# A change to a kernel

A Trainium2 kernel in raw Bass. Each change is traced through the code before it is run; then its result is given, and at the end why.

## The inputs

From the reference program:

~~~python
D_MODEL = 1024
BATCH = 1
SEQ = 256
DEPTH = 2
N_CONV_LAYERS = DEPTH // 2
N_ATTN_LAYERS = DEPTH - N_CONV_LAYERS
N_HEADS = 8
HEAD_DIM = D_MODEL // (2 * N_HEADS)
V_HEAD_DIM = 2 * HEAD_DIM
CONV_WIDTH = 31
FFN_CONV_WIDTH = 3
D_FF = ((8 * D_MODEL // 3 + 255) // 256) * 256
N_BUCKETS = 32
MAX_DISTANCE = 128
MAX_EXACT = N_BUCKETS // 2
Q_BLOCK = 128
EPS = 1e-6
N_MIXERS = 2
CHUNK = 64
RMS_EPS = 1e-6
RWKV_HEAD = 64
RWKV_HEADS = D_MODEL // RWKV_HEAD
DECAY_LORA = max(32, int(round(1.8 * D_MODEL ** 0.5 / 32)) * 32)
A_LORA = max(32, int(round(1.8 * D_MODEL ** 0.5 / 32)) * 32)
GATE_LORA = max(32, int(round(0.6 * D_MODEL ** 0.8 / 32)) * 32)
GN_EPS = 64e-5
N_SHIFT_MIX = 6
SGU_BLOCK = 128
D_SGU = D_MODEL
SGU_GROUPS = 8
SGU_GROUP_DIM = D_SGU // SGU_GROUPS
LN_EPS = 1e-5
D_FF_2 = -(-8 * D_MODEL // (3 * 256)) * 256
N_A = (DEPTH + 1) // N_MIXERS + (0 if N_MIXERS == 2 else 0)
N_B = DEPTH // N_MIXERS
_drawn_inputs = setup_inputs
def setup_inputs(seed=0):
    out = dict(first_inputs(seed))
    for name, value in second_inputs(seed + 1).items():
        if name != "x":
            out[name + "_2"] = value
    return out
def setup_inputs(seed=0):
    import zlib
    import numpy as np
    out = dict(_drawn_inputs(seed))
    spreads = {}
    factors = {'cm_b1': 2.966, 'rwkv_gn_b_2': 3.584, 'sgu_b_in_2': 4.847, 'sgu_ln_b_2': 8.0}
    for name, (base, spread) in spreads.items():
        noise = np.random.default_rng([zlib.crc32(name.encode()), seed]).standard_normal(out[name].shape)
        drawn = base * np.exp(spread * noise) if base else spread * noise
        out[name] = __import__('jax').numpy.asarray(drawn.astype(out[name].dtype))
    for name, factor in factors.items():
        out[name] = (out[name] * factor).astype(out[name].dtype)
    return out
~~~

## The kernel

This version passes the check below. Parts that the changes do not touch are left out, as marked.

~~~python
from contextlib import ExitStack
import math
import numpy as np
import concourse.bass as bass
from concourse import mybir
F32 = mybir.dt.float32
F32R = mybir.dt.float32r
ALU = mybir.AluOpType
ACT = mybir.ActivationFunctionType
AX_X = mybir.AxisListType.X
ds = bass.ds
P = 128
D = 1024
T = 256
DC = D // P
DFF = 2816
FC = DFF // P
# ... lines 18 to 21 left out
HEADS = 8
HEAD_DIM = 64
# ... lines 24 to 28 left out
RH = 16
RN = 64
LORA = 64
# ... lines 32 to 34 left out
KT, KT_DOWN = DC, FC // 2
# ... lines 36 to 91 left out
COL = {}
# ... lines 93 to 99 left out
CCOL = {}
_at = 0
for _n, _c in CONSTS:
    CCOL[_n] = _at
    _at += _c
NCONST = _at
TABLES = [("of_taps", 2 * TURNS), ("to_waves", 2 * TURNS), ("from_waves", WT * T)]
for _n, _c in TABLES:
    CCOL[_n] = _at
# ... lines 109 to 111 left out
def constants():
# ... lines 113 to 123 left out
    bucket = np.where(n < 16, n, np.minimum(large, 31)).astype(int)
# ... lines 125 to 145 left out
def program(nc, w8, w11, wmod, par, con, xin, relb, crow, lora_in, lora_out, sgu_ws, sgu_bs, out):
    scratch = nc.dram_tensor("rel_bias_rows", (HEADS, 384), F32, kind="Internal").ap()
    with ExitStack() as ctx:
        used = {}
        def S(name):
            if name not in used:
                used[name] = ctx.enter_context(nc.semaphore(name))
            return used[name]
# ... lines 154 to 167 left out
        X = fixed("X", [P, DC, T])
        par_sb = fixed("par_sb", [P, NPAR])
        con_sb = fixed("con_sb", [P, NCONST])
        root_at = top[0]
        root = fixed("root", [P, 2, T])
        inv = fixed("inv", [P, 2, T])
# ... lines 174 to 193 left out
        OH = at(2, "OH", [P, DC, T], F32R)
# ... lines 195 to 230 left out
        bias = at(11, "bias", [P, HEADS, T], F32R)
# ... lines 232 to 244 left out
        xs = at(9, "xs", [P, DC, T]), at(7, "xs_a", [P, DC, T]), at(8, "xs_g", [P, DC, T])
        l1 = at(10, "l1", [P, DC, 2 * LORA + 2 * P])
        l2 = at(12, "l2", [P, 3, D])
# ... lines 248 to 250 left out
        W_ = at(9, "W_", [P, DC, T])
        A_ = at(7, "A_", [P, DC, T])
        G_ = at(10, "G_", [P, DC, T])
# ... lines 254 to 265 left out
        BLK, NB, MAT = 32, 4, 2 * RH
# ... lines 267 to 273 left out
        VR = nc.alloc_sbuf_tensor_at("VR", [P, 2, D], F32, offset=hi_at)
# ... lines 275 to 294 left out
        ps01, ps23, ps45 = (ctx.enter_context(nc.psum_tensor(n, [P, 1024], F32)) for n in ("ps01", "ps23", "ps45"))
        PS = [x[:, 512 * n:512 * (n + 1)] for x in (ps01, ps23, ps45) for n in range(2)]
# ... lines 297 to 300 left out
        def col(name, n=0):
            return par_sb[:, COL[name] + n:COL[name] + n + 1]
        def cols(name, n, m):
            return par_sb[:, COL[name] + n:COL[name] + n + m]
        def const(name, width=P):
            return con_sb[:, CCOL[name]:CCOL[name] + width]
# ... lines 307 to 312 stand in the diff
        mm_done, evac_done = S("mm_done"), S("evac_done")
        mod_done = S("mod_done")
        par_landed, con_landed, x_landed = S("par_landed"), S("con_landed"), S("x_landed")
        operand_ready = S("operand_ready")
        ready_at, n = {}, 0
        for name in ("conv_up", "conv_down", "ffn0_up", "att_k", "att_q", "att_out", "ffn1_up", "rw_k", "rw_r",
# ... lines 319 to 323 left out
        for k, name in enumerate(("ffn0_down", "ffn1_down", "glu0_down", "glu1_down")):
# ... lines 325 to 356 left out
        FIRST_HEADS, OWN_STEPS = 5, 13
        SPREAD_BANK = 2, 7, 6, 2, 7, 4, 5, 3
        def weighed_at(m):
            return PS[7 if m < OWN_STEPS else 4 + m % 2][:, (m % 2) * P:(m % 2 + 1) * P]
        def head_sums(first, end):
            return PS[7 if end <= FIRST_HEADS else 3][:, T + 4 * first:T + 4 * end]
# ... lines 363 to 368 stand in the diff
                return
            eng.wait_ge(sem, value)
        def bodies(eng, name, body, peel_first=False, peel_last=False, peel_all=False):
            n = COUNT[name] // SLOTS
            if peel_all:
                for i in range(n):
                    body(i, i == n - 1)
                return
            a, b = int(peel_first), n - int(peel_last)
# ... lines 378 to 394 left out
            def add(self, ins):
                ins.then_inc(self.sem, 1)
                self.n += 1
# ... lines 398 to 403 left out
        def _(sp):
            sp.dma_start(cond[0:1], crow).then_inc(S("c_landed"), 16)
            def load_mod(m, s):
                wait(sp, mod_done, slot_free(m, s) if isinstance(m, int) else m)
# ... lines 408 to 412 left out
            def load_unit(name, i, r):
                kt = TILES[name]
                src = w8 if kt == KT else w11
                wait(sp, lo_made, START[name] - 3 + r + 4 * i)
# ... lines 417 to 428 left out
            def lora_weights():
                sp.wait_ge(evac_done, START["rw_k"])
                sp.dma_start(l1[:], lora_in.rearrange("p (c n) -> p c n", c=DC)).then_inc(S("late_landed"), 16)
                sp.dma_start(l2[:], lora_out.rearrange("p (c n) -> p c n", c=3)).then_inc(S("late_landed"), 16)
# ... lines 433 to 439 left out
            for m in range(MOD_START):
                load_mod(m, SLOT_OF[m])
                if m == 1:
                    sp.dma_start(con_sb[:, 0:EARLY], con[:, 0:EARLY]).then_inc(con_landed, 16)
# ... lines 444 to 446 left out
                if m == 9:
                    sp.dma_start(of_taps[:].rearrange("p a f -> p (a f)"),
                                 con[:, CCOL["of_taps"]:CCOL["of_taps"] + 2 * TURNS]).then_inc(S("filter_table"), 16)
# ... lines 450 to 452 left out
            def body(name, i):
                for r in range(SLOTS):
# ... lines 455 to 463 left out
                    if name == "conv_up" and isinstance(i, int) and i == 0 and r == SLOTS - 1:
                        sp.dma_start(tables[:], con[:, CCOL["to_waves"]:NTABLES]).then_inc(S("late_landed"), 16)
# ... lines 466 to 468 left out
            for name in NAMES:
                if name == "conv_down":
                    sp.dma_start(con_sb[:, EARLY:NCONST], con[:, EARLY:NCONST]).then_inc(S("late_landed"), 16)
# ... lines 472 to 484 left out
        def _(pe):
# ... lines 486 to 495 left out
            def to_waves(c):
                pe.wait_ge(S("dft_lo"), u_lo(c))
                wait(pe, S("spectrum_made"), c)
# ... lines 499 to 510 left out
            def from_waves(c):
                pe.wait_ge(S("dft_lo"), p_lo(c))
                wait(pe, S("cv_ready"), c)
# ... lines 514 to 530 left out
            def filter_waves():
# ... lines 532 to 540 left out
                for c in range(DC):
                    wait(pe, S("dft_hi"), c if c >= 2 else 0)
# ... lines 543 to 547 left out
            def two_units(name, oh, ol, fresh, after_chunk, beside):
                start = START[name]
                for r in range(2):
                    pe.wait_ge(lo_made, start + r + 1)
                    if not fresh:
                        wait(pe, evac_done, start + r - 3)
# ... lines 554 to 568 left out
            def layer(name, oh, ol, between=None, peel_first=False, fresh=False, after_chunk=None, beside=0, amid=None,
                      peel_all=False, together=False):
                kt, start = TILES[name], START[name]
                down = kt == KT_DOWN
                def body(i, last):
                    both = together and isinstance(i, int) and i == 0
                    if both:
                        two_units(name, oh, ol, fresh, after_chunk, beside)
                        for r in range(2):
                            if between and start:
                                between(i, r)
                    for r in range(2 if both else 0, SLOTS):
                        u = start + 4 * i + r
                        k0 = kt * (r % 2) if down else 0
                        bank = PS[r - r % 2 if down else r]
                        pe.wait_ge(lo_made, u + 1)
                        if not (fresh and isinstance(i, int) and i == 0):
                            wait(pe, evac_done, u - 3)
                        elif r == 0:
                            pe.wait_ge(evac_done, start)
                        for k in range(kt):
                            if r == 0 or (down and r == 1):
                                pe.wait_ge(S("hidden_split") if down else operand_ready, ready_at[name] + k0 + k + 1)
                            w = slice(k * P, (k + 1) * P)
                            first = k == 0 and (not down or r % 2 == 0)
                            final = k == kt - 1 and (not down or r % 2 == 1)
                            pe.matmul(bank[:, 0:T], lo[:, r, w], oh[:, k0 + k], start=first, stop=False)
                            pe.matmul(bank[:, 0:T], hi[:, r, w], ol[:, k0 + k], start=False, stop=False)
                            ins = pe.matmul(bank[:, 0:T], hi[:, r, w], oh[:, k0 + k], start=False, stop=final)
                            if amid and k == kt // 2 - 1:
                                amid(i, r)
                            if after_chunk and isinstance(i, int) and i == 0 and r < 3:
                                after_chunk(r, k)
                            if beside and isinstance(i, int) and i == 0 and r == 0 and k < kt - 1:
                                keep_busy(1, 7, beside)
                        ins.then_inc(mm_done, 1)
                        if between:
                            between(i, r)
                bodies(pe, name, body, peel_first=together or peel_first, peel_all=peel_all)
# ... lines 608 to 611 left out
            def spread_inverse(key, x):
                pe.wait_ge(S("inverse_made"), INVERSES[key])
                for h in range(2):
                    ins = pe.matmul(SPREAD[:, x * T + h * P:x * T + (h + 1) * P], tok[:, x, 2 + h:3 + h].to_broadcast([P, P]),
                                    ident, start=True, stop=True)
# ... lines 617 to 715 left out
            def scores(n):
# ... lines 717 to 720 left out
                wait(pe, S("att_exp"), 2 * n - 2)
# ... lines 722 to 724 left out
                for c in range(2):
                    rows = slice(HEAD_DIM * c, HEAD_DIM * (c + 1))
# ... lines 727 to 729 left out
            def turn_probs(m):
                pe.wait_ge(S("att_probs"), m + 1)
                wait(pe, S("aT_copied"), m)
# ... lines 733 to 740 left out
            def weigh_values(m):
                pe.wait_ge(S("v_copied"), 2 * (m // 2) + 2)
                pe.wait_ge(S("aT_copied"), m + 1)
                wait(pe, S("o_copied"), m)
# ... lines 745 to 764 left out
            def attend(s):
                if s % 2 == 0 and s >= 6:
                    wait(pe, S("o_copied"), s - 3)
# ... lines 768 to 779 left out
            for u in range(DC):
# ... lines 781 to 783 left out
                wait(pe, S("v_copied"), 2 * u - 2)
# ... lines 785 to 836 left out
            def kk_sum(c):
                pe.wait_ge(S("kksq_ready"), c + 1)
                half_sums(PS[4][0:RH, 0:T], (root, inv)[c % 2][:, 0], c).then_inc(S("kk_summed"), 1)
# ... lines 840 to 842 left out
            layer("rw_k", OH, OL, kk_sums, beside=P, together=True)
# ... lines 844 to 846 left out
            for k in range(DC):
                for j in range(2):
                    pe.wait_ge(S("xs_ready"), DC * j + k + 1)
                    ins = pe.matmul(PS[j][LORA * j:LORA * (j + 1), 0:T], l1[:, k, LORA * j:LORA * (j + 1)], xs[j][:, k],
                                    start=(k == 0), stop=(k == DC - 1))
                    if k == DC - 1:
# ... lines 853 to 885 stand in the diff
                for odd in range(2):
                    wait(pe, S("dg_made"), 4 * half_of + 2 * odd)
                    for q in range(4):
                        for j in range(NB):
                            for tb, b in ((0, 2 * half_of + odd), (1, 2 * half_of + 1 - odd)):
                                rows, c, blk = rows_of(b), 4 * half_of + q, slice(BLK * j, BLK * (j + 1))
                                ins = pe.matmul(PS[4 + tb][blk, (4 * b + q) * BLK:(4 * b + q + 1) * BLK],
                                                Bt_[rows, c, tb * P + BLK * j:tb * P + BLK * (j + 1)],
                                                AR[rows, c, tb, 0, blk], start=True, stop=True)
                                if (q, j) == (3, NB - 1):
                                    ins.then_inc(S("dg_made"), 1)
            def decayed_products(tb, g):
                wait(pe, S("at_copied"), 4 * tb + g)
# ... lines 899 to 925 left out
            for g in range(8):
                wait(pe, S("rwt_copied"), g - 3)
# ... lines 928 to 933 left out
            def gram(tb, g, qs, even_k, odd_k, even_b, odd_b):
                to = (g, even_k, even_b), (g + 1, odd_k, odd_b)
                for q in qs:
                    n = q - qs[0]
                    for b, pk, pb in to:
                        rows, tok, c = rows_of(b), slice(tb * P, (tb + 1) * P), 4 * (b // 2) + q
                        pe.matmul(PS[pk[n // 2]][:, (n % 2) * T:(n % 2 + 1) * T], Kt_[rows, c, tok],
                                  AR[rows, c, tb].rearrange("p a t -> p (a t)"), start=True, stop=True)
                    for b, pk, pb in to:
                        rows, tok, c = rows_of(b), slice(tb * P, (tb + 1) * P), 4 * (b // 2) + q
# ... lines 944 to 999 left out
            def z_part(k):
# ... lines 1001 to 1004 left out
                for b in (g, g + 1):
                    for q in range(4):
                        v = VR[:, tb, head(b, q) * RN:(head(b, q) + 1) * RN]
                        dst = bank_of(k)[:, (4 * (b % 2) + q) * RN:(4 * (b % 2) + q + 1) * RN]
# ... lines 1009 to 1110 left out
            for c in range(DC):
                wait(pe, S("gn_scaled"), c // 2 - 2)
# ... lines 1113 to 1143 left out
            def spatial(g):
                wait(pe, S("sgu_used"), g - 3)
# ... lines 1146 to 1157 left out
        def _(act):
            def weights_hi(name, i, r, kt):
                u = START[name] + 4 * i + r + LEAD
                s = (r + LEAD) % SLOTS
                act.wait_ge(raw_landed[s], 16 * (START[name] // 4 + (r + LEAD) // SLOTS + 1) + 16 * i)
                wait(act, mm_done, u - 3)
                act.activation(hi[:, s, 0:kt * P], raw[:, s, 0:kt * P], ACT.Copy).then_inc(hi_made, 1)
# ... lines 1165 to 1167 left out
            def layer(name, evacuate, peel_first=False, hold=False, peel_all=False, made=0, third=False):
                start, kt, nxt = START[name], TILES[name], next_tiles(name)
                def body(i, last):
                    for r in range(SLOTS):
                        if isinstance(i, int) and i == 0 and r < made:
                            pass
                        elif not (last and r >= LEAD):
                            weights_hi(name, i, r, kt)
                        elif nxt and not hold:
                            weights_hi(name, i, r, nxt)
                        if third and last and r == SLOTS - 1:
                            weights_hi(name, i, SLOTS, nxt)
                        evacuate(i, r, start + 4 * i + r)
                bodies(act, name, body, peel_first=peel_first or start == 0 or made > 0, peel_last=(nxt != kt or start == 0 or third),
                       peel_all=peel_all)
            def copy_out(dst, func=ACT.Copy, b=None, scale=1.0):
                def evacuate(i, r, u):
                    act.wait_ge(mm_done, u + 1)
                    c = 4 * i + r
                    o = dst[:].rearrange("p c t -> p (c t)")[:, ds(T * c, T)]
                    if b is None:
                        ins = act.activation(o, PS[r][:, 0:T], func, scale=scale)
                    else:
                        ins = act.activation(o, PS[r][:, 0:T], func, bias=par_sb[:, ds(COL[b[0]] + b[1] + c, 1)])
                    ins.then_inc(evac_done, 1)
# ... lines 1193 to 1199 stand in the diff
                    if down and r % 2 == 0:
                        return
                    act.wait_ge(mm_done, u + 1)
                    c = 2 * i + r // 2 if down else 4 * i + r
                    src = PS[r - 1 if down else r][:, 0:T]
                    if biased:
                        act.activation(flatSQ[:, ds(T * c, T)], src, ACT.Square, bias=par_sb[:, ds(COL["cm_b2"] + c, 1)]
                                       ).then_inc(S("ysq_ready"), 1)
                        act.activation(flatY[:, ds(T * c, T)], src, ACT.Identity, scale=gain(c), bias=bgain[:, ds(c, 1)]
                                       ).then_inc(evac_done, 1)
                    else:
                        act.activation(flatSQ[:, ds(T * c, T)], src, ACT.Square).then_inc(S("ysq_ready"), 1)
                        act.activation(flatY[:, ds(T * c, T)], src, ACT.Copy, scale=gain(c)
# ... lines 1213 to 1218 left out
            def take_root(dst, sums, mean, e, summed, count, done):
                act.wait_ge(summed, count)
                act.activation(dst, sums, ACT.Sqrt, scale=mean, bias=e).then_inc(done, 1)
            def scaled_hi(n, gain):
                for c in range(0, DC, 2):
                    for k in (c, c + 1):
                        wait_x(act, n - 1, k)
                        act.activation(OH[:, k], X[:, k], ACT.Copy, scale=gain(k)).then_inc(S("oh_ready"), 1)
# ... lines 1227 to 1253 left out
            def conv_ffn_up(name, l):
                def evacuate(i, r, u):
# ... lines 1256 to 1260 left out
                    wait(act, S("prod_made"), pair - 1)
                    act.activation(tmp[:, kind, q], PS[r][:, 0:T], ACT.Identity, scale=flatpar[:, ds(w, 1)],
                                   bias=flatpar[:, ds(b, 1)]).then_inc(S("tap2_made"), 1)
# ... lines 1264 to 1286 left out
            act.activation(tapsT[0:TAPS].rearrange("p c n -> p (c n)"), ps01[0:TAPS], ACT.Copy).then_inc(S("dft_hi"), 1)
            act.preload_act_table(ACT.Sigmoid)
            for c in range(DC):
                act.wait_ge(S("dft_summed"), SUMMED["filter", c])
                both = (ps01 if c % 2 else ps23)[:].rearrange("p (a n) -> p a n", a=2)[:, :, 0:TURNS]
                act.activation(filters[:, c], both, ACT.Copy).then_inc(S("dft_hi"), 1)
                if c in (1, 2):
                    act.wait_ge(raw_landed[c - 1], 16)
                    act.activation(hi[:, c - 1, 0:KT * P], raw[:, c - 1, 0:KT * P], ACT.Copy).then_inc(hi_made, 1)
            norm(0, [(OH, 0, 0)])
            def gated_hi(c):
# ... lines 1298 to 1300 left out
                act.activation(utH[:, c % 2].rearrange("p h n -> p (h n)"), PS[4][:, 0:T], ACT.Copy).then_inc(S("dft_hi"), 1)
# ... lines 1302 to 1307 left out
            def conv_out(c):
                act.wait_ge(S("dft_summed"), SUMMED["from", c])
                act.activation(cv[:, c], PS[7][:, 0:T], ACT.Identity, bias=col("cm_dwb", c)).then_inc(S("cv_ready"), 1)
            def conv_up(i, r, u):
# ... lines 1312 to 1319 left out
                wait(act, evac_done, START["conv_up"] + 4 * i + r - 3)
                act.activation(tmp[:, 0, r // 2], PS[r][:, 0:T], ACT.Sigmoid,
                               bias=par_sb[:, ds(COL["cm_b1"] + DC + c, 1)]).then_inc(S("glu_gate"), 1)
                if c == 0:
                    act.wait_ge(S("late_landed"), 32)
                    act.activation(dH[:].rearrange("p h f -> p (h f)"), tables[:, 0:2 * TURNS], ACT.Copy).then_inc(S("dft_hi"), 1)
                if c == 1:
                    act.activation(cH[:].rearrange("p k t -> p (k t)"), tables[:, 2 * TURNS:], ACT.Copy).then_inc(S("dft_hi"), 1)
# ... lines 1328 to 1341 left out
            for c in range(DC + 1):
                if c < DC:
                    act.wait_ge(S("cv_scaled"), c + 1)
                    act.activation(Y[:, c], cv[:, c], ACT.Silu, bias=col("cm_ln_b", c)).then_inc(S("cv_silu"), 1)
                if c:
                    act.wait_ge(S("cv_silu"), c)
                    act.activation(OH[:, c - 1], Y[:, c - 1], ACT.Copy).then_inc(S("oh_ready"), 1)
# ... lines 1349 to 1357 left out
            def query_hi(c):
                act.wait_ge(S("ht_ready"), 2 * DC + c + 1)
                act.activation(PH[:, c], HT[:, c], ACT.Identity, bias=mods[:, 48 + c:49 + c]).then_inc(S("oh_ready"), 1)
# ... lines 1361 to 1371 left out
            def queries_and_biases(i, r, u):
                queries_out(i, r, u)
                if 4 * i + r == 1:
                    act.wait_ge(S("lam_sum"), 1)
                    act.activation(small[:, 4:6], PS[7][:, 0:2], ACT.Exp).then_inc(S("lam_exp"), 1)
                if 4 * i + r == 2:
                    act.wait_ge(S("bias_landed"), 16)
                    act.wait_ge(operand_ready, ready_at["att_q"] + DC)
                    act.activation(identR[:], ident, ACT.Copy).then_inc(S("bias_hi"), 1)
                    act.activation(bias[:], biasrev[:, :, ::-1], ACT.Copy, scale=-1.0).then_inc(S("bias_hi"), 1)
            layer("att_q", queries_and_biases, peel_all=True)
            NA = 2 * HEADS
            def exponents(n):
# ... lines 1385 to 1387 left out
                wait(act, S("att_probs"), n - 1)
                for c in range(2):
                    act.activation(pr[:, s, c, 0:nk], banks[c][:, T - nk:T], ACT.Exp, scale=-1.0,
                                   bias=small[:, 8 + 2 * s + c:9 + 2 * s + c],
                                   accum_out=small[:, 12 + 2 * s + c:13 + 2 * s + c]).then_inc(S("att_exp"), 1)
            def turned_probs(m):
                nk = P * (m % 2 + 1)
                act.wait_ge(S("aT_done"), m + 1)
                wait(act, S("pv_done"), m - 3)
                act.activation(aT[:, m % 4, 0:nk], PS[6][:, (m % 2) * P:(m % 2) * P + nk], ACT.Copy).then_inc(S("aT_copied"), 1)
            def head_out(m):
# ... lines 1399 to 1402 left out
                if m % 2:
                    act.wait_ge(S("o_copied"), m + 1)
                    wait(act, S("ostat_done"), h - 1)
# ... lines 1406 to 1410 left out
            def head_hi(c):
                act.wait_ge(S("o_normed"), c + 1)
                act.activation(OH[:, c], O[:, c], ACT.Copy).then_inc(S("oh_ready"), 1)
# ... lines 1414 to 1442 left out
            def mixed_hi(n, dst, chunks):
                for c in chunks:
                    act.wait_ge(S("xt_ready"), DC * n + c + 1)
                    act.activation(dst[:, c], xt[:, c % 4], ACT.Copy).then_inc(S("xh_ready"), 1)
            mixed_hi(0, OH, range(DC))
            def keys_out(i, r, u):
                k = 4 * i + r
                act.wait_ge(mm_done, u + 1)
                wait(act, S("kk_summed"), k - 1)
                act.activation((root, inv)[k % 2][:, 0], PS[r][:, 0:T], ACT.Square, scale=col("k_k", k)
                               ).then_inc(S("kksq_ready"), 1)
                act.activation(K_[:, k], PS[r][:, 0:T], ACT.Copy).then_inc(evac_done, 1)
# ... lines 1455 to 1484 stand in the diff
                    for g in (2 * k, 2 * k + 1):
                        act.wait_ge(S("cum_ready"), g + 1)
                        act.activation(E1[:, 4 * g:4 * g + 4], cum[:, 4 * g:4 * g + 4], ACT.Exp, scale=-KAPPA
                                       ).then_inc(S("e1_ready"), 1)
                        act.wait_ge(S("e1_ready"), g + 1)
                        act.activation(E2[:, 4 * g:4 * g + 4], cum[:, 4 * g:4 * g + 4], ACT.Exp, scale=KAPPA
                                       ).then_inc(S("e2_ready"), 1)
                copy_out(R_)(i, r, u)
                if k in (5, 6):
                    act.wait_ge(S("abt_made"), 2 * (k - 4))
# ... lines 1495 to 1501 stand in the diff
                act.wait_ge(S("at_done"), n + 1)
                act.activation(flat(AT[:, 4 * n:4 * n + 4]), PS[6 + n % 2][:, :], ACT.Copy).then_inc(S("at_copied"), 1)
            def values_out(i, r, u):
                k = 4 * i + r
                if k == 0:
                    act.wait_ge(S("k_scaled"), 4)
# ... lines 1508 to 1511 left out
            layer("rw_v", values_out, peel_first=True, hold=True)
            for g in range(8):
                act.wait_ge(S("rwt_done"), g + 1)
                dst = (VR if g < 4 else Btok)[:, (g % 4) // 2, (g % 2) * 512:(g % 2 + 1) * 512]
                act.activation(dst, PS[g % 4][:, :], ACT.Copy).then_inc(S("rwt_copied"), 1)
            def blocks_of(bank, rows, width):
                return bank[rows, :].rearrange("p (n w) -> p n w", w=width)
            def place_diagonal(b):
                rows = slice(BLK * b, BLK * (b + 1))
                act.activation(TT[rows, :, rows], TTd[rows], ACT.Copy).then_inc(S("diag_placed"), 1)
            act.wait_ge(S("tm_made"), 1)
            act.activation(Tm[BLK:2 * BLK, :, BLK:], Tm[BLK:2 * BLK, :, 0:BLK], ACT.Copy).then_inc(S("level_by_act"), 1)
# ... lines 1524 to 1558 left out
            def y_copy(k):
                tb, g = PAIRS[k]
                act.wait_ge(S("yc_done"), k + 1)
                act.activation(Yc[:, 2 * g:2 * g + 4, tb * P:(tb + 1) * P],
                               bank_of(k)[:, :].rearrange("p (q t) -> p q t", q=4), ACT.Copy).then_inc(S("yc_copied"), 1)
# ... lines 1564 to 1568 left out
            for c in range(4):
                act.activation(G2[:, c], G_[:, c], ACT.Copy, scale=col("gn_w", c)).then_inc(S("g_scaled"), 1)
            z_copy(2)
            for c in range(4, DC):
                act.activation(G2[:, c], G_[:, c], ACT.Copy, scale=col("gn_w", c)).then_inc(S("g_scaled"), 1)
# ... lines 1574 to 1591 left out
            for p in range(DC // 2):
                act.wait_ge(S("yg_ready"), p + 1)
                act.activation(OH[:, 2 * p:2 * p + 2], Yc[:, 2 * p:2 * p + 2], ACT.Copy).then_inc(S("oh_ready"), 2)
# ... lines 1595 to 1615 left out
            def gate_norm(i, r, u):
# ... lines 1617 to 1624 left out
                if k in (4, 5):
                    for c in range(4 * (k - 4), 4 * (k - 4) + 4):
                        act.wait_ge(S("v_scaled"), c + 1)
                        act.activation(Vs_[:, c], Vs_[:, c], ACT.Identity, bias=col("sgu_ln_b", c)).then_inc(S("vn_ready"), 1)
                if k == 6:
                    for g in range(4):
                        act.wait_ge(S("turned"), g + 3)
                        act.activation(VNT[:, g // 2, 4 * (g % 2):4 * (g % 2) + 4].rearrange("p g c -> p (g c)"),
                                       PS[4 + g][:, :], ACT.Copy).then_inc(S("turned_copied"), 1)
            layer("sgu_u", gate_norm, peel_first=True, peel_all=True, third=True)
            for c in range(DC):
                act.wait_ge(S("us_ready"), c + 1)
                act.activation(OH[:, c], Us_[:, c], ACT.Copy).then_inc(S("oh_ready"), 1)
# ... lines 1638 to 1645 left out
        def _(dve):
            chain = Chain(dve, S("dve_chain"))
# ... lines 1648 to 1660 left out
            def layer(name, evacuate=None, peel_all=False, peel_first=False, hold=False, ahead=None, made=0, last_riders=True, third=False, results_first=False):
                start, kt, nxt = START[name], TILES[name], next_tiles(name)
                def body(i, last):
                    for r in range(SLOTS):
                        if ahead:
                            ahead(i, r)
                        if evacuate and results_first:
                            evacuate(i, r, start + 4 * i + r)
                        if isinstance(i, int) and i == 0 and r < made:
                            pass
                        elif not (last and r >= LEAD):
                            weights_lo(name, i, r, kt)
                        elif nxt and not hold:
                            weights_lo(name, i, r, nxt)
                        if third and last and r == SLOTS - 1:
                            weights_lo(name, i, SLOTS, nxt)
                        if evacuate and not results_first:
                            evacuate(i, r, start + 4 * i + r)
                        for m, s, landed in riders(name, i, r) if last_riders or not (last and r == SLOTS - 1) else ():
                            mod_unit(m, s, landed)
                if peel_all:
                    for i in range(COUNT[name] // SLOTS):
                        body(i, i == COUNT[name] // SLOTS - 1)
                else:
                    bodies(dve, name, body, peel_first=peel_first or made > 0, peel_last=(nxt != kt or third))
# ... lines 1686 to 1699 left out
                def add(c, m=2):
                    dve.wait_ge(S("y_scaled"), DC * n + c + m)
                    dve.tensor_tensor(X[:, c:c + m], X[:, c:c + m], Y[:, c:c + m], ALU.add).then_inc(S("x_added"), m)
# ... lines 1703 to 1872 left out
            def rows_out(i, r, u):
                if 4 * i + r == 2:
                    dve.wait_ge(S("rows_done"), 1)
                    dve.tensor_tensor(xt[0:HEADS].rearrange("p a t -> p (a t)")[:, 0:384], PS[7][0:HEADS, 0:384],
                                      con_sb[0:HEADS, CCOL["future"]:CCOL["future"] + 384], ALU.add).then_inc(S("bias_rows"), 1)
# ... lines 1878 to 1884 left out
            def product(q, pair, a, b):
                dve.wait_ge(S("silu_made"), pair + 1)
                wait(dve, S("hidden_split"), pair - 1)
# ... lines 1888 to 1905 left out
            def glu_up(name, n):
                def evacuate(i, r, u):
# ... lines 1908 to 1914 left out
                    dve.tensor_tensor(tmp[:, 0, q], PS[r - 1][:, 0:T], inv[:, 1], ALU.mult).then_inc(S("gate_scaled"), 1)
                    dve.tensor_tensor(tmp[:, 1, q], PS[r][:, 0:T], inv[:, 1], ALU.mult).then_inc(evac_done, 2)
# ... lines 1917 to 1929 left out
            def key_out(k):
                dve.wait_ge(mm_done, START["att_k"] + k + 1)
                dve.tensor_tensor(K[:, k], PS[k % 4][:, 0:T], inv[:, 1], ALU.mult).then_inc(evac_done, 1)
# ... lines 1933 to 1968 left out
            def value_out(c):
                dve.wait_ge(mm_done, START["att_v"] + c + 1)
                wait(dve, S("v_turned"), c - 1)
# ... lines 1972 to 1977 left out
            def lowest(n):
                s, nk = n % 2, P * (n % 2 + 1)
                wait(dve, S("att_exp"), 2 * n - 2)
# ... lines 1981 to 1984 left out
            def probabilities(m):
# ... lines 1986 to 1988 left out
                wait(dve, S("aT_done"), m - 1)
# ... lines 1990 to 2039 left out
            def mixed(dst, j, c, sem):
                stt(out=dst, in0=XX[:, c], scalar=col("mix", DC * j + c), in1=H[:, c, 1:], op0=ALU.mult, op1=ALU.add
                    ).then_inc(sem, 1)
            def mixed_xt(j, n, c):
                wait(dve, operand_ready, ready_at["rw_k"] + DC * n + c - 3)
# ... lines 2045 to 2049 left out
            for p in range(DC // 2 + 1):
# ... lines 2051 to 2063 left out
                if p:
                    for k in (c - 2, c - 1):
                        mixed_lo(0, OH, OL, k)
            def low_rank_inputs(i, r, u):
                k = 4 * i + r
                if k < 4:
                    for c in range(4 * (k % 2), 4 * (k % 2) + 4):
                        mixed(xs[k // 2][:, c], 3 + k // 2, c, S("xs_ready"))
                else:
                    p = 2 * (k - 4)
                    for c in (p, p + 1):
                        mixed_xt(0, 1, c)
                    if p:
# ... lines 2077 to 2082 stand in the diff
                    mixed_lo(1, RH2, RL2, DC - 2 + c)
            dve.wait_ge(mm_done, START["rw_r"])
            for c in range(DC + 2):
                if c < DC:
                    mixed_xt(2, 2, c)
                if c >= 2:
                    mixed_lo(2, OH, OL, c - 2)
            chain.add(dve.memset(cum[:, :, 0:1], 0.0))
# ... lines 2091 to 2097 stand in the diff
            chain.link(dve.tensor_copy(mid[:, 0], cum[:, :, P // 2]))
            for g in range(4):
                js = slice(4 * g, 4 * g + 4)
                dve.tensor_tensor(cum[:, js], cum[:, js], mid[:, 0, js].unsqueeze(2).to_broadcast([P, 4, P + 1]), ALU.subtract
                                  ).then_inc(S("cum_ready"), 1)
            dve.wait_ge(S("stage_root"), 4)
            chain.link(dve.tensor_scalar(inv[0:RH, 1], inv[0:RH, 1], 1e-12, None, ALU.max))
            dve.reciprocal(inv[0:RH, 1], inv[0:RH, 1]).then_inc(S("kkinv_ready"), 1)
            chain.add(stt(out=centre, in0=heads_ones, scalar=-1 / RN, in1=ident, op0=ALU.mult, op1=ALU.add))
            def flat_blocks(x, p):
                return x[:, 2 * p:2 * p + 2].rearrange("p c (b t) -> p (c b) t", b=2)
            def key_direction(c):
                dve.wait_ge(S("kk_spread"), c + 1)
                stt(out=KK[:, c], in0=K_[:, c], scalar=col("k_k", c), in1=PS[5 + c % 3][:, 0:T], op0=ALU.mult, op1=ALU.mult
# ... lines 2112 to 2127 left out
            def key_parts(i, r, u):
# ... lines 2129 to 2147 left out
                if k >= 6:
                    dve.wait_ge(S("key_scale"), 4 * (k - 5))
                    for p in (2 * k - 12, 2 * k - 11):
                        two = slice(2 * p, 2 * p + 2)
                        dve.tensor_tensor(K_[:, two], K_[:, two], A_[:, two], ALU.mult).then_inc(S("k_scaled"), 1)
# ... lines 2153 to 2188 left out
            def gram_masks(k, b):
                dve.wait_ge(S("gram_done"), 2 * k + b % 2 + 3)
                wait(dve, S("yc_done"), k - 1)
# ... lines 2192 to 2205 left out
            def state_out(k):
# ... lines 2207 to 2209 left out
                for b in (g, g + 1):
                    rows, first = rows_of(b), head(b, 0)
# ... lines 2212 to 2218 left out
            def level_copy(to, bank, rows, width):
                dve.tensor_copy(to, blocks_of(bank, rows, width)).then_inc(S("level_by_dve"), 1)
# ... lines 2221 to 2270 left out
            dve.wait_ge(S("stage_root"), 5)
            dve.reciprocal(products[0:RH], root[0:RH, 0]).then_inc(S("gninv_ready"), 1)
# ... lines 2273 to 2467 left out
~~~

## The check

Each version is built for the chip and then run in the instruction-level simulator with its race detector on. The run must end, and the outputs must be finite and agree with the reference within bounds. A version can fail by a data race, a semaphore race, a deadlock, NaN or inf, wrong values, a read of memory that it has not written, or a refusal by the build. The simulator fills memory that was never written with NaN and refuses most reads of bytes that still belong to an earlier tile.

## Change 1, to the kernel above

~~~diff
--- before.py
+++ after.py
@@ -307,6 +307,8 @@
         eps, ln_eps, gn_eps = (con_sb[:, CCOL["eps"] + n:CCOL["eps"] + n + 1] for n in range(3))
         ident, ones, heads_ones = const("ident"), const("ones"), const("heads")
         centre = const("bucket")
+        REST = 32
+        fold = con_sb[:, CCOL["bucket"] + P:CCOL["bucket"] + P + REST]
         raw_landed = [S(f"raw_landed{s}") for s in range(SLOTS)]
         mod_landed = [S(f"mod_landed{s}") for s in range(EARLY_SLOTS)]
         hi_made, lo_made = S("hi_made"), S("lo_made")
@@ -363,6 +365,8 @@
         PAIRS = [(tb, g) for tb in range(2) for g in (0, 2)]
         TOKEN_HALVES = slice(0, RN), slice(RN, P)
         HALVES = [(0, BLK), (2 * BLK, 3 * BLK)]
+        PAIR_AT = [max(3 * c - 1, 0) for c in range(DC)]
+        GATE_AT = [3 * c + 4 for c in range(DC - 1)] + [3 * DC - 1]
         block = ctx.enter_context(nc.Block())
         def wait(eng, sem, value):
             if isinstance(value, int) and value <= 0:
@@ -853,33 +857,51 @@
                         ins.then_inc(S("lora1_done"), 1)
             kk_sum(DC - 1)
             pe.wait_ge(evac_done, START["rw_r"])
-            for j in range(2):
-                for k in range(DC):
-                    pe.wait_ge(S("xs_ready"), 2 * DC + k + 1)
-                    ins = pe.matmul(PS[2 + j][:, 0:T], l1[:, k, 2 * LORA + P * j:2 * LORA + P * (j + 1)], xs[2][:, k],
-                                    start=(k == 0), stop=(k == DC - 1))
-                ins.then_inc(S("lora1_done"), 1)
-            for j in range(3 * DC):
-                bank = PS[5 + j % 3]
-                wait(pe, S("lora2_used"), j - 2)
-                if j < 2 * DC:
-                    c, b = j // 2, j % 2
+            def gate_rest(k):
+                rows = slice(REST * (k % 4), REST * (k % 4 + 1))
+                return pe.matmul(PS[3][rows, 0:T], l1[:, k, 2 * LORA + P:2 * LORA + P + REST], xs[2][:, k], start=(k < 4), stop=(k >= 4))
+            for k in range(DC):
+                pe.wait_ge(S("xs_ready"), 2 * DC + k + 1)
+                ins = pe.matmul(PS[2][:, 0:T], l1[:, k, 2 * LORA:2 * LORA + P], xs[2][:, k], start=(k == 0), stop=(k == DC - 1))
+                if k == DC - 1:
+                    ins.then_inc(S("lora1_done"), 1)
+                if k % 4 == 3:
+                    for m in range(k - 3, k + 1):
+                        ins = gate_rest(m)
+            ins.then_inc(S("lora1_done"), 1)
+            def second_factors(c):
+                for b in range(2):
                     rows = slice(LORA * b, LORA * (b + 1))
+                    if c >= 2:
+                        pe.wait_ge(S("lora2_used"), PAIR_AT[c - 2] + b + 1)
                     pe.wait_ge(S("lora1_used"), b + 1)
-                    ins = pe.matmul(bank[:, 0:T], l2[rows, 0, c * P:(c + 1) * P], root[rows, 0], start=True, stop=True)
-                else:
-                    c = j - 2 * DC
-                    pe.wait_ge(S("lora1_used"), 4)
-                    pe.matmul(bank[:, 0:T], l2[:, 1, c * P:(c + 1) * P], root[:, 1], start=True, stop=False)
-                    ins = pe.matmul(bank[:, 0:T], l2[:, 2, c * P:(c + 1) * P], inv[:, 0], start=False, stop=True)
-                ins.then_inc(S("lora2_done"), 1)
+                    pe.matmul(PS[b if c % 2 else 5 + b][:, 0:T], l2[rows, 0, c * P:(c + 1) * P], root[rows, 0],
+                              start=True, stop=True).then_inc(S("lora2_done"), 1)
+            def gate_factors(c):
+                if c >= 2:
+                    pe.wait_ge(S("lora2_used"), GATE_AT[c - 2] + 1)
+                pe.wait_ge(S("lora1_used"), 5)
+                dst = PS[2 if c % 2 else 7][:, 0:T]
+                pe.matmul(dst, l2[:, 1, c * P:(c + 1) * P], root[:, 1], start=True, stop=False)
+                pe.matmul(dst, l2[0:REST, 2, c * P:(c + 1) * P], inv[0:REST, 0], start=False, stop=True
+                          ).then_inc(S("lora2_done"), 1)
+            second_factors(0)
+            second_factors(1)
+            pe.wait_ge(S("lora1_used"), 4)
+            pe.matmul(PS[3][0:REST, T:2 * T], fold, inv[:, 0], start=True, stop=True).then_inc(S("lora1_done"), 1)
+            gate_factors(0)
+            for c in range(2, DC):
+                second_factors(c)
+                gate_factors(c - 1)
+            gate_factors(DC - 1)
+            pe.wait_ge(S("lora2_used"), PAIR_AT[DC - 1] + 2)
             def kk_spreads(i, r):
                 k = 4 * i + r
-                if k == 0:
+                if k == 1:
                     pe.wait_ge(S("lora2_used"), 3 * DC)
                     pe.wait_ge(S("kkinv_ready"), 1)
                     pe.wait_ge(S("head_rows_made"), 1)
-                for c in range(3 * k, min(3 * k + 3, DC)):
+                for c in range(max(3 * k - 3, 0), min(3 * k, DC)):
                     wait(pe, S("kk_ready"), c - 2)
                     spread_halves(PS[5 + c % 3][:, 0:T], head_rows_k, inv[0:RH, 1], c).then_inc(S("kk_spread"), 1)
             def diagonal_products(half_of):
@@ -1193,7 +1215,8 @@
                 return evacuate
             flatY, flatSQ = (x[:].rearrange("p c t -> p (c t)") for x in (Y, SQ))
             def with_square(n, down, gain, biased=False):
-                act.preload_act_table(ACT.Sqrt)
+                if n not in (2, 4):
+                    act.preload_act_table(ACT.Sqrt)
                 if n < 4:
                     act.wait_ge(S("gate_ready"), n + 1)
                 def evacuate(i, r, u):
@@ -1455,30 +1478,38 @@
                 if k >= 4:
                     mixed_hi(1, RH2, range(2 * (k - 4), 2 * (k - 4) + 2))
             layer("rw_k", keys_out, made=2)
-            act.preload_act_table(ACT.Tanh)
+            act.preload_act_table(ACT.Sigmoid)
             act.wait_ge(S("lora1_done"), 1)
             act.activation(root[0:LORA, 0], PS[0][0:LORA, 0:T], ACT.Tanh).then_inc(S("lora1_used"), 1)
             act.wait_ge(S("lora1_done"), 2)
             act.activation(root[LORA:P, 0], PS[1][LORA:P, 0:T], ACT.Copy).then_inc(S("lora1_used"), 1)
-            act.preload_act_table(ACT.Sigmoid)
-            mixed_hi(2, OH, range(DC))
+            mixed_hi(2, OH, range(DC - 4))
             act.wait_ge(S("lora1_done"), 3)
             act.activation(root[:, 1], PS[2][:, 0:T], ACT.Sigmoid).then_inc(S("lora1_used"), 1)
             act.wait_ge(S("lora1_done"), 4)
-            act.activation(inv[:, 0], PS[3][:, 0:T], ACT.Sigmoid).then_inc(S("lora1_used"), 1)
-            for j in range(3 * DC):
-                act.wait_ge(S("lora2_done"), j + 1)
-                src = PS[5 + j % 3][:, 0:T]
-                if j == 2 * DC:
-                    act.activation(inv[0:RH, 1], PS[4][0:RH, 0:T], ACT.Sqrt).then_inc(S("stage_root"), 1)
-                    act.preload_act_table(ACT.Exp)
-                if j >= 2 * DC:
-                    ins = act.activation(G_[:, j - 2 * DC], src, ACT.Copy)
-                elif j % 2 == 0:
-                    ins = act.activation(W_[:, j // 2], src, ACT.Sigmoid, bias=col("w0", j // 2))
-                else:
-                    ins = act.activation(A_[:, j // 2], src, ACT.Sigmoid, bias=col("a0", j // 2))
-                ins.then_inc(S("lora2_used"), 1)
+            act.activation(inv[:, 0], PS[3][:, 0:T], ACT.Copy).then_inc(S("lora1_used"), 1)
+            def second_out(c):
+                for b, (dst, bias) in enumerate(((W_, "w0"), (A_, "a0"))):
+                    act.wait_ge(S("lora2_done"), PAIR_AT[c] + b + 1)
+                    act.activation(dst[:, c], PS[b if c % 2 else 5 + b][:, 0:T], ACT.Sigmoid, bias=col(bias, c)
+                                   ).then_inc(S("lora2_used"), 1)
+            def gate_out(c):
+                act.wait_ge(S("lora2_done"), GATE_AT[c] + 1)
+                act.activation(G_[:, c], PS[2 if c % 2 else 7][:, 0:T], ACT.Copy).then_inc(S("lora2_used"), 1)
+            second_out(0)
+            second_out(1)
+            act.wait_ge(S("lora1_done"), 5)
+            act.activation(inv[0:REST, 0], PS[3][0:REST, T:2 * T], ACT.Sigmoid).then_inc(S("lora1_used"), 1)
+            gate_out(0)
+            for c in range(2, DC):
+                if c < 6:
+                    mixed_hi(2, OH, [c + 2])
+                second_out(c)
+                gate_out(c - 1)
+            gate_out(DC - 1)
+            weights_hi("rw_r", 0, 0, KT)
+            act.activation(inv[0:RH, 1], PS[4][0:RH, 0:T], ACT.Sqrt).then_inc(S("stage_root"), 1)
+            act.preload_act_table(ACT.Exp)
             def decays(i, r, u):
                 k = 4 * i + r
                 if k < 2:
@@ -1495,7 +1526,7 @@
                     for c in range(4 * (k - 5), 4 * (k - 5) + 4):
                         act.activation(A_[:, c], A_[:, c], ACT.Identity, scale=col("k_a", c), bias=mid_ka[:, c:c + 1]
                                        ).then_inc(S("key_scale"), 1)
-            layer("rw_r", decays, peel_first=True)
+            layer("rw_r", decays, peel_first=True, made=1)
             def flat(x):
                 return x.rearrange("p q t -> p (q t)")
             def at_copy(n):
@@ -2077,6 +2108,7 @@
                         for c in (p - 2, p - 1):
                             mixed_lo(1, RH2, RL2, c)
             layer("rw_k", low_rank_inputs, peel_all=True, made=1)
+            chain.add(dve.tensor_reduce(fold, ident.rearrange("p (j i) -> p i j", i=REST), AX_X, ALU.add))
             for c in range(DC):
                 mixed(xs[2][:, c], 5, c, S("xs_ready"))
                 if c < 2:
@@ -2091,7 +2123,7 @@
             chain.add(dve.tensor_scalar(mid_ka[:], cols("k_a", 0, DC), -1.0, 1.0, ALU.mult, ALU.add))
             for j in range(2 * DC):
                 if j % 2 == 0:
-                    dve.wait_ge(S("lora2_used"), j + 1)
+                    dve.wait_ge(S("lora2_used"), PAIR_AT[j // 2] + 1)
                 chain.add(dve.tensor_tensor_scan(cum[:, j, 1:P + 1], ones, W_[:, j // 2, (j % 2) * P:(j % 2 + 1) * P], 0.0,
                                                  ALU.mult, ALU.add))
             chain.sync()
~~~

### Trace

1. Hunks in order.
 - Names: `REST = 32`; `fold` is a 32-column view of `con_sb` at `CCOL["bucket"] + P`.
 - `PAIR_AT`, `GATE_AT`: index tables for `lora2_done`/`lora2_used`.
 - PE: the second gate half becomes four 32-row partial sums in PS[3], a `fold` matmul into PS[3][0:32, 256:512], and second factors over PS[5], PS[6], PS[0], PS[1], PS[7], PS[2]. `kk_spreads` starts at k=1.
 - `with_square`: preload skipped for n 2 and 4.
 - ACT: new order of `mixed_hi(2, ...)`, new evacuations, `weights_hi("rw_r", 0, 0, KT)` and `Sqrt` moved, `made=1`.
 - DVE: `fold` is computed after rw_k; the scan waits on `PAIR_AT`.

2. Arithmetic of the gate. GATE_LORA = round(0.6·256/32)·32 = 160 = 128 + 32, so only 32 columns of the second half are real. `l1` has 384 columns and the slice 256:288 fits. `gate_rest(k)` puts k and k+4 in quadrant k%4: k=0..3 with `start`, k=4..7 with `stop`. At k=3 the loop runs m=0..3, at k=7 m=4..7. The Trainium skill's PSUM page clears written-bits per bank × quadrant, so the four open groups do not clear each other. They are four column tiles of one K=128 row tile, which that page allows in one bank. Quadrant starts 0, 32, 64, 96 are also used by the existing `PS[4 + tb][blk, ...]` output.

3. Does `fold` add the right rows? `ident.rearrange("p (j i) -> p i j", i=REST)` gives [128, 32, 4]; reduced over X, `fold[p, i]` is 1 where p % 32 == i. `fold.T @ inv[:, 0]` sums the four quadrants into rows 0:32. Sigmoid comes after the sum, as it must, and the first ACT pass is now `Copy`. Output, input and `con_sb` are F32. Values hold.

4. Are the `fold` columns free? `centre` is columns 0:128 of the bucket block, `fold` 128:160. The width of that block is in left-out `CONSTS`; the relative-bias rows read 384 columns, which agrees with a block wider than 160. Its earlier attention use lies behind `rows_done`, long past on DVE. Nothing printed contradicts the placement.

5. Who orders the DVE write of `fold` before PE reads it? `chain.add` increments only `dve_chain`, which PE does not wait for. The next DVE instructions are `mixed(xs[2][:, c], 5, c, S("xs_ready"))`, and PE waits `xs_ready` up to 2·8+8 = 24 before `fold`. DVE's queue is strict FIFO, so a later instruction's completion covers the earlier write. The kernel uses that rule already: in `glu_up` the read of PS[r - 1] increments `gate_scaled`, while PE reuses the bank on `evac_done` from the following instruction. Ordered.

6. Count tables. PE order is pair0 (0,1), pair1 (2,3), gate0 (4), pair2 (5,6), gate1 (7), ..., pair7 (20,21), gate6 (22), gate7 (23). `PAIR_AT` = 0,2,5,8,11,14,17,20; `GATE_AT` = 4,7,10,13,16,19,22,23. ACT evacuates in the same order. Total 24 = `3 * DC`. The scan waits `PAIR_AT[j // 2] + 1`, which is exactly W_[c]. A_[7] needs 22; later DVE readers of A_ stand behind `stage_root` 4, now incremented after all evacuations. Closed.

7. Banks during the factors.
 - c=1 writes PS[0] after `lora1_used` 1 and PS[1] after 2, the reads of those very banks.
 - c=2, b=0 reuses PS[5] after `lora2_used` 1; c=3 reuses PS[0] after 3; c=7, b=1 reuses PS[1] after `PAIR_AT[5]+2` = 16.
 - gate0 writes PS[7], gate1 PS[2] after `lora1_used` 5, which includes the PS[2] sigmoid. gate7 reuses PS[2] after `GATE_AT[5]+1` = 20.
 - `fold` writes PS[3] after `lora1_used` 4, so ACT's read of the other half is over; ACT reads it after `lora1_done` 5.
 - In a gate group K=128 is followed by K=32 on row group 0. The first occupies every row group, so this is not a pair of disjoint row tiles running side by side.

8. Handing banks to rw_r. PE waits `lora2_used` 22: PS[0] and PS[1] are free. Could unit 2 overwrite PS[2] before `gate_out(7)`? `kk_spreads` for k=1 runs before r=2 and waits `lora2_used` 24. PS[3] is released by then too. Could `keep_busy(1, 7, beside)` hit PS[7] while gate6 is read? The rw_r call is left out; in the old order the last factor, j=23, also used PS[7] without a wait before unit 0, so a nonzero `beside` would already have collided there. Closed on that.

9. SBUF reuse. `inv[:, 0]` is written by ACT after `lora1_done` 4, past `kk_sum(7)`. Rows 0:32 are overwritten after `lora1_done` 5, past the `fold` read. G_ shares place with `l1`; all `l1` reads precede `lora1_done` 4. W_ and A_ share places with xs[0] and xs[1], both read before `lora2_done` 1. PS[4] is now read by Sqrt later, but spreads wait `kkinv_ready`, which follows it, and go to PS[5..7].

10. Deadlock: ACT against DVE. `mixed_hi(2, OH, range(4))` needs `xt_ready` 17..20. DVE issues those after all `xs_ready` and after rw_k's matmuls, needing only lo parts from earlier chunks. Chunks 4..7 come at c=2..5, before `second_out(c)`. DVE's scan waits for `lora2_used` only after its mixing loop, and PE's factors need no mixed chunk. No cycle.

11. Deadlock: the early `weights_hi`. It waits for raw data of unit S+LEAD and `mm_done` at S+LEAD−3; the printed last-trip logic (r ≥ LEAD) makes the next layer's lead units. `stage_root` now depends on this. Could SP hold that load behind a rider that DVE consumes in rw_r? DVE's own first `weights_lo` in rw_r already needs that unit before its r=0 riders, so the load cannot depend on them. With `made=1` ACT skips exactly r=0, and `made > 0` peels the first trip; `hi_made` order is kept.

12. Deadlock: delayed spreads. Now k=1 gives chunks 0..2, k=2 3..5, k=3 6..7. Batch k needs lo of unit S+k. With the lead, DVE has made that part one or two trips before. ACT's first `copy_out` needs unit S only, which has no spread before it. The chunk numbers waited for in `key_parts` are left out, so this rests on the usual two or three chunks a trip. Unit S+3 waits `evac_done` S, already reached.

13. Tables. Tanh after a Sigmoid preload: the Trainium skill's ScalarE page lists tanh in the sigmoid set and says loads are inserted before activations that need one. Preload removals affect time only.

14. Weighing. No fault stands. The riskiest new access is the PE read of `fold`; the `xs_ready` waits on later DVE instructions close it. Next are the delayed spreads, whose DVE consumer is partly unprinted. Forecast: the version should pass.

Verdict before the run: it passes the check (chance of passing: 81 in 100).

### Result

The version passed the check.

## Why change 1 passed

A near version failed with a data race:

~~~text
PsumBankConflict: PSUM bank conflict (core 0): Activation READ(ps45) and the earlier PE WRITE(ps45) both use PSUM bank 5, partitions 0-31, and nothing orders them: the earlier instruction is PE instruction #5353 and engine Activation is only synchronized with PE instructions through #5351.
Prior Instruction I-4709 :  PE Matmult wait:S[lora1_used]>=1 out=[dt.float32@ps45_set+768:[[1024, 128], [1, 256]]] in=[dt.float32@root_56_set:[[512, 64], [1, 256]], dt.float32@l2_123_set+128:[[3072, 64], [1, 128]]] start_tensor_calc=True stop_tensor_calc=True tile_size=(64, 128) tile_position=(0, 0)  update:S[lora2_done]++1
[cut]
~~~

From that version to this one:

~~~diff
--- before.py
+++ after.py
@@ -876,5 +876,5 @@
                         pe.wait_ge(S("lora2_used"), PAIR_AT[c - 2] + b + 1)
                     pe.wait_ge(S("lora1_used"), b + 1)
-                    pe.matmul(PS[5 + b][:, c % 2 * T:(c % 2 + 1) * T], l2[rows, 0, c * P:(c + 1) * P], root[rows, 0],
+                    pe.matmul(PS[b if c % 2 else 5 + b][:, 0:T], l2[rows, 0, c * P:(c + 1) * P], root[rows, 0],
                               start=True, stop=True).then_inc(S("lora2_done"), 1)
             def gate_factors(c):
@@ -882,5 +882,5 @@
                     pe.wait_ge(S("lora2_used"), GATE_AT[c - 2] + 1)
                 pe.wait_ge(S("lora1_used"), 5)
-                dst = PS[7][:, c % 2 * T:(c % 2 + 1) * T]
+                dst = PS[2 if c % 2 else 7][:, 0:T]
                 pe.matmul(dst, l2[:, 1, c * P:(c + 1) * P], root[:, 1], start=True, stop=False)
                 pe.matmul(dst, l2[0:REST, 2, c * P:(c + 1) * P], inv[0:REST, 0], start=False, stop=True
@@ -895,4 +895,5 @@
                 gate_factors(c - 1)
             gate_factors(DC - 1)
+            pe.wait_ge(S("lora2_used"), PAIR_AT[DC - 1] + 2)
             def kk_spreads(i, r):
                 k = 4 * i + r
@@ -1491,9 +1492,9 @@
                 for b, (dst, bias) in enumerate(((W_, "w0"), (A_, "a0"))):
                     act.wait_ge(S("lora2_done"), PAIR_AT[c] + b + 1)
-                    act.activation(dst[:, c], PS[5 + b][:, c % 2 * T:(c % 2 + 1) * T], ACT.Sigmoid, bias=col(bias, c)
+                    act.activation(dst[:, c], PS[b if c % 2 else 5 + b][:, 0:T], ACT.Sigmoid, bias=col(bias, c)
                                    ).then_inc(S("lora2_used"), 1)
             def gate_out(c):
                 act.wait_ge(S("lora2_done"), GATE_AT[c] + 1)
-                act.activation(G_[:, c], PS[7][:, c % 2 * T:(c % 2 + 1) * T], ACT.Copy).then_inc(S("lora2_used"), 1)
+                act.activation(G_[:, c], PS[2 if c % 2 else 7][:, 0:T], ACT.Copy).then_inc(S("lora2_used"), 1)
             second_out(0)
             second_out(1)
~~~

The riskiest place is the pipelining of the second factors: while ACT reads the result of chunk c, PE writes that of chunk c+1. In the near version both lay in one bank: `PS[5 + b][:, c % 2 * T:(c % 2 + 1) * T]` splits a bank into column halves. The wait on `PAIR_AT[c - 2] + b + 1` covers only the chunk two back, so PE's write for c=1 had no order with ACT's read for c=0. The message names this: the PE write at `ps45_set+768`, an offset of 512 + 256 (bank 5, second half), against an ACT read of bank 5, "nothing orders them".

The deciding rule is in the message and in the Trainium skill's PSUM page: two engines conflict by bank and quadrant, even at disjoint columns.

Here `PS[b if c % 2 else 5 + b][:, 0:T]` and `PS[2 if c % 2 else 7][:, 0:T]` put neighbouring chunks in different banks, so the two-back wait is enough. PS[0] and PS[1] are first written after `lora1_used` 1 and 2, the reads of those banks. PS[2] follows `lora1_used` 5. The added wait `PAIR_AT[DC - 1] + 2` = 22 frees PS[0] and PS[1] before rw_r reuses them.

On a chip. No chip run of this version is shown, and a pass in the simulator leaves that open.

The trace in hindsight. The forecast was right. Step 7 decided it: it follows reused banks (PS[0], PS[1], PS[2], PS[3] and PS[5]) to the ACT reads that free them, and step 8 adds the hand-over to rw_r. Both track banks, which is the near version's fault, though neither says that column halves would conflict. Recounted: `PAIR_AT` ends at 20, `GATE_AT` at 23, total 24; waits 16, 20 and 22 agree. Step 4 (width of the bucket block), step 8 (`beside` of rw_r) and step 12 (chunks awaited in `key_parts`) rested on left-out lines; the pass settles them for the simulator only. Step 5's order through a later DVE completion was accepted by the race detector.

To carry over. When a change double-buffers PSUM results between PE and ACT with a wait two items back, check that neighbouring items lie in different banks, since column halves of one bank still conflict.
